# A change to a kernel

A Trainium2 kernel in raw Bass. Each change is traced through the code before it is run; then its result is given, and at the end why.

## The inputs

From the reference program:

~~~python
D_MODEL = 1024
BATCH = 1
SEQ = 1024
DEPTH = 1
DEC_BATCH = 8
DEC_SEQ = 16
PAST_LEN = 128
CHUNK = 64
Q_BLOCK = 128
HEAD_DIM = 64
SB_HEADS = 8
FOX_HEADS = 8
SB_WIDTH = SB_HEADS * HEAD_DIM
FOX_WIDTH = FOX_HEADS * HEAD_DIM
IN_WIDTH = 3 * SB_WIDTH + 3 * FOX_WIDTH + FOX_HEADS
N_GROUPS = 4
EXPERTS_PER_GROUP = 4
N_EXPERTS = N_GROUPS * EXPERTS_PER_GROUP
TOP_K = 2
EXPERT_HIDDEN = 256
N_MOD = 6
RMS_EPS = 1e-6
kernel_name = 'stickbreak_fox_hmoe_stream_step'
_drawn_inputs = setup_inputs
def setup_inputs(seed: int = 0) -> dict:
    key = jax.random.key(seed)
    ks = jax.random.split(key, 32)
    f32 = jnp.float32
    def nrm(k, shape, scale):
        return jax.random.normal(k, shape, f32) * scale
    d = D_MODEL
    return {
        'x_prompt': nrm(ks[0], (BATCH, SEQ, d), 1.0),
        'x_sample': nrm(ks[1], (DEC_BATCH, DEC_SEQ, d), 1.0),
        'cache_sb_k': nrm(ks[2], (DEPTH, DEC_BATCH, SB_HEADS, PAST_LEN, HEAD_DIM), 1.0),
        'cache_sb_v': nrm(ks[3], (DEPTH, DEC_BATCH, SB_HEADS, PAST_LEN, HEAD_DIM), 1.0),
        'cache_fox_k': nrm(ks[4], (DEPTH, DEC_BATCH, FOX_HEADS, PAST_LEN, HEAD_DIM), 1.0),
        'cache_fox_v': nrm(ks[5], (DEPTH, DEC_BATCH, FOX_HEADS, PAST_LEN, HEAD_DIM), 1.0),
        'cache_fox_logf': jax.nn.log_sigmoid(2.0 + nrm(ks[6], (DEPTH, DEC_BATCH, FOX_HEADS, PAST_LEN), 1.0)),
        'c_prompt': nrm(ks[7], (BATCH, d), 1.0),
        'c_sample': nrm(ks[8], (DEC_BATCH, d), 1.0),
        'w_ada': nrm(ks[9], (DEPTH, d, N_MOD * d), d ** -0.5),
        'b_ada': nrm(ks[10], (DEPTH, N_MOD * d), 0.01),
        'g_mix': 1.0 + nrm(ks[11], (DEPTH, d), 0.02),
        'w_in': nrm(ks[12], (DEPTH, d, IN_WIDTH), d ** -0.5),
        'b_f': 2.0 + nrm(ks[13], (DEPTH, FOX_HEADS), 0.1),
        'w_ba': nrm(ks[14], (DEPTH, SB_WIDTH, d), SB_WIDTH ** -0.5),
        'w_bb': nrm(ks[15], (DEPTH, FOX_WIDTH, d), FOX_WIDTH ** -0.5),
        'w_gate': nrm(ks[16], (DEPTH, d, 2 * d), d ** -0.5),
        'b_gate': nrm(ks[17], (DEPTH, 2 * d), 0.01),
        'w_out': nrm(ks[18], (DEPTH, d, d), d ** -0.5),
        'g_moe': 1.0 + nrm(ks[19], (DEPTH, d), 0.02),
        'w_rg': nrm(ks[20], (DEPTH, d, N_GROUPS), d ** -0.5),
        'b_rg': nrm(ks[21], (DEPTH, N_GROUPS), 0.01),
        'w_re': nrm(ks[22], (DEPTH, d, N_EXPERTS), d ** -0.5),
        'b_re': nrm(ks[23], (DEPTH, N_EXPERTS), 0.01),
        'w1': nrm(ks[24], (DEPTH, N_EXPERTS, d, EXPERT_HIDDEN), d ** -0.5),
        'w3': nrm(ks[25], (DEPTH, N_EXPERTS, d, EXPERT_HIDDEN), d ** -0.5),
        'w2': nrm(ks[26], (DEPTH, N_EXPERTS, EXPERT_HIDDEN, d), EXPERT_HIDDEN ** -0.5),
        'g_final': 1.0 + nrm(ks[27], (d,), 0.02),
    }
def setup_inputs(seed=0):
    import zlib
    import numpy as np
    out = dict(_drawn_inputs(seed))
    spreads = {}
    factors = {'b_gate': 22.662,
     'b_rg': 55.438,
     'b_re': 60.634,
     'g_final': 30.141,
     'g_mix': 2.779,
     'cache_fox_logf': 2.843,
     'g_moe': 3.749}
    for name, (base, spread) in spreads.items():
        noise = np.random.default_rng([zlib.crc32(name.encode()), seed]).standard_normal(out[name].shape)
        drawn = base * np.exp(spread * noise) if base else spread * noise
        out[name] = __import__('jax').numpy.asarray(drawn.astype(out[name].dtype))
    for name, factor in factors.items():
        out[name] = (out[name] * factor).astype(out[name].dtype)
    return out
~~~

## The kernel

This version passes the check below. Parts that the changes do not touch are left out, as marked.

~~~python
import concourse.bass as bass
from concourse import mybir
from contextlib import ExitStack
F32 = mybir.dt.float32
F32R = mybir.dt.float32r
BF16 = mybir.dt.bfloat16
I32 = mybir.dt.int32
ACT = mybir.ActivationFunctionType
ALU = mybir.AluOpType
AX = mybir.AxisListType.X
P = 128
D = 1024
KD = D // P
SEQ = 1024
NB, NQ, PAST = 8, 16, 128
T = SEQ + NB * NQ
TT = T // P
CH = 384
NC = T // CH
HD, H = 64, 8
PAIRS = H // 2
PASTS = NB * PAST
SB_Q, SB_K, SB_V = 0, 512, 1024
FX_Q, FX_K, FX_V, FX_F = 1536, 2048, 2560, 3072
NG, EG, NE, EH = 4, 4, 16, 256
SLOT_TILES = 33
SLOTS = SLOT_TILES * P
MASKED = -1.0e30
EPS = 1e-6
class Count:
    def __init__(self, sem, base=0):
        self.sem, self.base, self.n = sem, base, 0
    def inc(self, ins):
        ins.then_inc(self.sem, 1)
        self.n += 1
        return self.value()
    def value(self):
        return self.base + self.n
    def then_wait(self, eng, ins):
        eng.wait_ge(self.sem, self.inc(ins))
def program(nc, x_prompt, x_sample, cache_sb_k, cache_sb_v, cache_fox_k, cache_fox_v, cache_fox_logf,
            c_prompt, c_sample, w_ada, b_ada, g_mix, w_in, b_f, w_ba, w_bb, w_gate, b_gate, w_out,
# ... lines 43 to 45 left out
    ada_d = scratch("ada_d", (6, NB + 1, D))
    qkhi_d = scratch("qkhi_d", (2 * KD, P, T))
    qklo_d = scratch("qklo_d", (2 * KD, P, T))
    kchi_d = scratch("kchi_d", (KD, P, PASTS))
    kclo_d = scratch("kclo_d", (KD, P, PASTS))
    v_d = scratch("v_d", (T, D))
    F_d = scratch("F_d", (H, SEQ + PASTS + P))
    gate_d = scratch("gate_d", (2 * KD, P, T))
    x1_d = scratch("x1_d", (T, D))
    h2_d = scratch("h2_d", (T, D))
    moe_d = scratch("moe_d", (SLOTS, D))
    top = ExitStack()
    def holder(ctx, stage):
        taken = []
        def give_back():
            nc.clear_and_free_semaphores(taken)
            nc.all_engine_barrier()
        def sem(name):
            taken.append(nc.alloc_semaphore(f"{stage}_{name}"))
            return taken[-1]
        if stage != "all":
            ctx.callback(give_back)
        sb = lambda name, shape, dt=F32: ctx.enter_context(nc.sbuf_tensor(f"{stage}_{name}", shape, dt))
        return sb, sem
    with top:
        sb, sem = holder(top, "all")
        ident = sb("ident", [P, P])
        identb = sb("identb", [P, P], BF16)
        ones = sb("ones", [P, P])
        eps = sb("eps", [P, 1])
        vecT = sb("vecT", [P, 2 * KD])
        G = top.enter_context(nc.psum_tensor("G", [P, 6, 512], F32))
        TB = top.enter_context(nc.psum_tensor("TB", [P, 2, 512], F32))
        def stage_pre(hhi, hlo, chi, clo):
            ctx = ExitStack()
# ... lines 81 to 114 stand in the diff
                        r, half = GROUPS[c // 4]
                        if c >= 4:
                            sp.wait_ge(w_lo, c - 3)
                        col = r * D + half * 512
                        sp.dma_start(raw[c % 4][:], w_ada_v[:, 2 * (c % 4):2 * (c % 4) + 2, col:col + 512]).then_inc(w_in_[c % 4], 16)
                    def load_x(t):
                        src = x_prompt[0, t * P:(t + 1) * P, :] if t < TT - 1 else x_sample.rearrange("b i n -> (b i) n")
# ... lines 122 to 135 stand in the diff
                    step.inc(pool.memset(ident[:], 0.0))
                    step.inc(pool.memset(ones[:], 1.0))
                    step.then_wait(pool, pool.memset(eps[:], EPS))
# ... lines 139 to 243 stand in the diff
                            dve.wait_ge(chunk_done, c - 2)
# ... lines 245 to 285 stand in the diff
                sb, sem = holder(ctx, "proj")
                wraw = [sb(f"wraw{j}", [P, KD, P]) for j in range(3)]
                whi = [sb(f"whi{j}", [P, KD, P], F32R) for j in range(2)]
                wlo = [sb(f"wlo{j}", [P, KD, P], F32R) for j in range(2)]
                wvhi = sb("wvhi", [P, KD, 512], F32R)
                wvlo = sb("wvlo", [P, KD, 512], F32R)
                ohi = [sb(f"ohi{j}", [P, T], F32R) for j in range(2)]
                olo = [sb(f"olo{j}", [P, T], F32R) for j in range(2)]
                full = [sb(f"full{j}", [P, T]) for j in range(2)]
                tok = [sb(f"tok{j}", [P, 3 * 512]) for j in range(2)]
                cache = [sb(f"cache{j}", [P, NB, P]) for j in range(2)]
                chi = sb("chi", [P, PASTS], F32R)
                clo = sb("clo", [P, PASTS], F32R)
                bf = sb("bf", [H, 1])
                F = sb("F", [H, SEQ + PASTS + P])
                zero = sb("zero", [H, 1])
                z, e, cl = full[0][0:H, :], full[1][0:H, :], cache[0][0:H].rearrange("h b n -> h (b n)")
                NR = NB + 1
                w_in_ = [sem(f"w_in{j}") for j in range(3)]
                cache_in = [sem(f"cache_in{j}") for j in range(2)]
                bf_in, cl_in, padded = sem("bf_in"), sem("cl_in"), sem("padded")
                w_hi, w_lo, prod_done, ev_act, ev_dve, k_full = (sem("w_hi"), sem("w_lo"), sem("prod_done"), sem("ev_act"), sem("ev_dve"), sem("k_full"))
                k_turned, k_taken, c_turned, c_hi, c_lo = sem("k_turned"), sem("k_taken"), sem("c_turned"), sem("c_hi"), sem("c_lo")
                f_act, f_dve, e_ready, logf_ready, F_ready = sem("f_act"), sem("f_dve"), sem("e_ready"), sem("logf_ready"), sem("F_ready")
                o_out = [sem(f"o_out{j}") for j in range(2)]
                t_out = [sem(f"t_out{j}") for j in range(2)]
                g_out = [sem(f"g_out{j}") for j in range(2)]
                c_out, lf_out = sem("c_out"), sem("lf_out")
                a_in, a_out = [sem(f"a_in{j}") for j in range(2)], [sem(f"a_out{j}") for j in range(2)]
                a_step = sem("a_step")
                block = ctx.enter_context(nc.Block())
                w_v = w_in[0].rearrange("(k p) n -> p k n", p=P)
                wg_v = w_gate[0].rearrange("(k p) n -> p k n", p=P)
                qk = lambda p: [("q", 0, p), ("k", 0, p), ("q", 1, p), ("k", 1, p)]
                units = ([("f",)] + [("v", 0, c) for c in range(3)] + qk(0) + [("v", 1, c) for c in range(3)] +
# ... lines 321 to 326 left out
                def wide_chunk(src, col, c, last_use):
                    return (src[:, 2 * c:2 * c + 2, col:col + 512], wvhi[:, 2 * c:2 * c + 2, :].rearrange("p k n -> p (k n)"),
                            wvlo[:, 2 * c:2 * c + 2, :].rearrange("p k n -> p (k n)"), last_use)
                def add(step, chunk):
                    splits[step].append(len(chunks))
                    chunks.append(chunk)
                def add_col(step, u):
                    kind = units[u]
                    if kind[0] == "f":
                        src, m = w_v[:, :, FX_F:FX_F + H], 0
                    elif kind[0] == "g":
                        src, m = wg_v[:, :, kind[1] * P:(kind[1] + 1) * P], len(ring)
                    else:
                        col = {("q", 0): SB_Q, ("k", 0): SB_K, ("q", 1): FX_Q, ("k", 1): FX_K}[kind[0:2]] + kind[2] * P
                        src, m = w_v[:, :, col:col + P], len(ring)
# ... lines 342 to 344 left out
                    add(step, (src, whi[m % 2][:, :, 0:n], wlo[m % 2][:, :, 0:n], last_use))
                    need[u] = len(chunks)
                add_col(0, 0)
                for c in range(4):
                    add(0, wide_chunk(w_v, SB_V, c, None))
                for u in (1, 2, 3):
                    need[u] = len(chunks)
                for u in range(1, NU):
                    if units[u][0] not in "va":
                        add_col(u, u)
                    if FIRST_COL + 1 <= u < FIRST_COL + 5:
                        add(u, wide_chunk(w_v, FX_V, u - FIRST_COL - 1, FIRST_COL - 1))
# ... lines 357 to 359 left out
                    for ahead in (1, 0):
                        if u + ahead < NU and units[u + ahead][0] == "a":
                            _, r, half = units[u + ahead]
                            last_use = u + ahead - 3 if (r, half) != (2, 0) else FIRST_COL + 6
                            for c in (0, 1) if ahead else (2, 3):
                                add(u, wide_chunk(wa_v, r * D + half * 512, c, last_use))
# ... lines 366 to 376 left out
                V_STORES, K_STORES = lambda c: 16 * (1 + (3 if c < 2 else 2 + NB)), 16 * (2 + NB)
                t_bytes = [V_STORES(x[2]) if x[0] == "v" else K_STORES for x in units if x[0] in "vk"]
                t_before = [[sum(b for i, b in enumerate(t_bytes[:n]) if i % 2 == j) for n in range(len(t_bytes) + 1)] for j in range(2)]
                def banks(u):
                    return G[:, 3 * (u % 2):3 * (u % 2) + 3, :]
                def turned_k(m, part):
                    return (TB[:, 0, :], TB[:, 1, :], TB[:, 0, 0:P])[part]
                @block.gpsimd
                def _(pool):
                    pool.memset(whi[0][:].bitcast(F32), 0.0).then_inc(padded, 1)
                    pool.memset(wlo[0][:].bitcast(F32), 0.0).then_inc(padded, 1)
                    pool.memset(zero[:], 0.0).then_inc(padded, 1)
                @block.sync
                def _(sp):
                    def load(c):
                        if c >= 3:
                            sp.wait_ge(w_lo, c - 2)
                        src, hi, _, _ = chunks[c]
# ... lines 395 to 397 left out
                        sp.dma_start(dst, src).then_inc(w_in_[c % 3], 16)
                    def load_cache(c):
# ... lines 400 to 402 left out
                        src = (cache_fox_k if f else cache_sb_k)[0].rearrange("b h k d -> k h b d")
                        for h in range(2):
                            sp.dma_start(cache[c % 2][:, :, h * HD:(h + 1) * HD], src[:, 2 * p + h]).then_inc(cache_in[c % 2], 16)
                    def store(u):
                        kind = units[u]
                        if kind[0] == "f":
                            sp.wait_ge(logf_ready, 1)
                            sp.dma_start(lf_p[0, 0], z[:, 0:SEQ]).then_inc(lf_out, 16)
                            sp.dma_start(lf_s[0].rearrange("b h i -> h b i"), z[:, SEQ:T].rearrange("h (b i) -> h b i", i=NQ)).then_inc(lf_out, 16)
                            sp.wait_ge(F_ready, 1)
                            sp.dma_start(F_d, F[:]).then_inc(lf_out, 16)
                        elif kind[0] == "v":
# ... lines 415 to 420 left out
                            for i in range(3):
# ... lines 422 to 425 left out
                                else:
                                    for b in range(NB):
                                        sp.dma_start(o_s[0, b].rearrange("h q d -> q h d"),
                                                     tv[b * NQ:(b + 1) * NQ, i, :].rearrange("q (h d) -> q h d", d=HD)).then_inc(t_out[j], 16)
                        elif kind[0] in "qk":
# ... lines 431 to 435 left out
                        elif kind[0] == "a":
                            _, r, half = kind
                            sp.wait_ge(ev_dve, dve_n[u])
                            sp.dma_start(ada_d[r, :, half * 512:(half + 1) * 512], tok[a_n[u] % 2][0:NR, 0:512]).then_inc(a_out[a_n[u] % 2], 16)
# ... lines 440 to 443 left out
                    def store_k(u):
# ... lines 445 to 448 left out
                        kt = tok[j][:, 0:T].rearrange("p (t n) -> p t n", n=P)
# ... lines 450 to 452 left out
                        for b in range(NB):
                            sp.dma_start(o_s[0, b, 2 * p:2 * p + 2].rearrange("h q d -> q h d"),
                                         kt[b * NQ:(b + 1) * NQ, TT - 1, :].rearrange("q (h d) -> q h d", d=HD)).then_inc(t_out[j], 16)
                    def load_bias(u):
                        _, r, half = units[u]
# ... lines 458 to 463 left out
                        col = r * D + half * 512
                        sp.dma_start(stage[0:NR, 512:1024], b_ada[:, col:col + 512].to_broadcast([NR, 512])).then_inc(a_in[a_n[u] % 2], 16)
                        sp.dma_start(stage[0:NR, 1024:1536], g_moe[:, half * 512:(half + 1) * 512].to_broadcast([NR, 512])).then_inc(a_in[a_n[u] % 2], 16)
                    def store_cache(c):
                        sp.wait_ge(c_hi, c + 1)
                        sp.dma_start(kchi_d[c], chi[:].bitcast(F32)).then_inc(c_out, 16)
                        sp.wait_ge(c_lo, c + 1)
                        sp.dma_start(kclo_d[c], clo[:].bitcast(F32)).then_inc(c_out, 16)
# ... lines 472 to 502 left out
                def _(pe):
                    pe.wait_ge(padded, 3)
                    def turn_k(u, part):
# ... lines 506 to 512 left out
                        src = full[m % 2]
                        for b in range(4 * part, min(4 * part + 4, TT)):
                            x = pe.transpose(turned_k(m, part)[:, (b % 4) * P:(b % 4 + 1) * P], src[:, b * P:(b + 1) * P], ident[:])
                        x.then_inc(k_turned, 1)
                    def turn_cache(c):
# ... lines 518 to 520 left out
                        else:
                            pe.wait_ge(c_lo, c)
                        for b in range(NB):
                            x = pe.transpose(TB[:, b // 4, (b % 4) * P:(b % 4 + 1) * P], cache[c % 2][:, b, :], ident[:])
                        x.then_inc(c_turned, 1)
                    for u in range(NU):
                        kind = units[u]
                        g = 3 * (u % 2)
                        pe.wait_ge(w_lo, need[u])
# ... lines 530 to 533 left out
                        for k in range(KD):
                            if kind[0] == "v":
                                for i in range(3):
                                    t = 3 * kind[2] + i
                                    for q, (a, w) in enumerate(((hhi, wvhi), (hhi, wvlo), (hlo, wvhi))):
                                        m = pe.matmul(G[:, g + i, :], a[:, k, t * P:(t + 1) * P], w[:, k, :],
                                                      start=k == 0 and q == 0, stop=k == KD - 1 and q == 2)
                            elif kind[0] == "a":
                                for q, (a, w) in enumerate(((cshi, wvhi), (cshi, wvlo), (cslo, wvhi))):
                                    m = pe.matmul(G[:, g, :], a[:, k, :], w[:, k, :], start=k == 0 and q == 0, stop=k == KD - 1 and q == 2)
# ... lines 544 to 559 left out
                def _(act):
                    def high(c):
# ... lines 562 to 565 left out
                        src = wraw[c % 3][:, :, 0:H] if c == 0 else wraw[c % 3][:]
                        if len(hi.shape) == 2:
                            src = src.rearrange("p k n -> p (k n)")
                        act.activation(hi, src, ACT.Copy).then_inc(w_hi, 1)
                    act.wait_ge(padded, 3)
                    for u in range(NU):
# ... lines 572 to 578 left out
                        if c is not None:
# ... lines 580 to 582 left out
                            act.activation(chi[:].rearrange("p (c n) -> p c n", n=512), TB[:, 0:2, :], ACT.Copy).then_inc(c_hi, 1)
                        if kind[0] != "a":
                            act.wait_ge(prod_done, u + 1)
                        src = banks(u)[:, :, 0:CH]
                        three = lambda b: b[:].rearrange("p (c n) -> p c n", n=CH)
                        if kind[0] == "f":
# ... lines 589 to 593 left out
                            step.then_wait(act, act.activation(e, z, ACT.Abs))
                            step.then_wait(act, act.activation(e, e, ACT.Exp, scale=-1.0))
                            act.activation(e, e, ACT.Ln, bias=1.0).then_inc(e_ready, 1)
                        elif kind[0] == "v":
# ... lines 598 to 600 left out
                            act.activation(tok[n % 2][:].rearrange("p (c n) -> p c n", n=512), banks(u), ACT.Copy).then_inc(ev_act, 1)
                        elif kind[0] in "qk":
                            n = o_n[u] - 1
                            if kind[0] == "k":
# ... lines 605 to 609 left out
                                act.activation(three(full[m % 2]), src, ACT.Copy).then_inc(k_full, 1)
                            if n >= 2:
                                act.wait_ge(o_out[n % 2], 32 * (n // 2))
                            act.activation(three(ohi[n % 2]), src, ACT.Copy, scale=scale_of(kind)).then_inc(ev_act, 1)
                        elif kind[0] == "g":
# ... lines 615 to 620 left out
                            act.activation(three(full[j]), src, ACT.Sigmoid, bias=vecT[:, kind[1]:kind[1] + 1]).then_inc(ev_act, 1)
                @block.vector
                def _(dve):
                    def low(c):
                        _, hi, lo, last_use = chunks[c]
                        dve.wait_ge(w_hi, c + 1)
                        if last_use is not None:
                            dve.wait_ge(prod_done, last_use + 1)
                        src = wraw[c % 3][:, :, 0:H] if c == 0 else wraw[c % 3][:]
                        if len(hi.shape) == 2:
                            src = src.rearrange("p k n -> p (k n)")
                        dve.tensor_tensor(lo, src, hi.bitcast(F32), ALU.subtract).then_inc(w_lo, 1)
                    def forget():
                        step = Count(f_dve)
                        dve.wait_ge(e_ready, 1)
                        dve.scalar_tensor_tensor(z, z, 0.0, e, ALU.min, ALU.subtract).then_inc(logf_ready, 1)
# ... lines 637 to 640 left out
                        for b in range(NB):
                            lo, new = SEQ + b * PAST, SEQ + PASTS + b * NQ
                            step.then_wait(dve, dve.tensor_tensor_scan(F[:, lo:lo + PAST], cl[:, b * PAST:(b + 1) * PAST],
# ... lines 644 to 649 left out
                    for u in range(NU):
# ... lines 651 to 665 left out
                        if c is not None:
                            dve.wait_ge(c_hi, c + 1)
                            if c:
                                dve.wait_ge(c_out, 32 * c)
                            dve.tensor_tensor(clo[:].rearrange("p (c n) -> p c n", n=512), TB[:, 0:2, :],
                                              chi[:].bitcast(F32).rearrange("p (c n) -> p c n", n=512), ALU.subtract).then_inc(c_lo, 1)
                        if kind[0] == "f":
                            forget()
                        elif kind[0] in "qk":
# ... lines 675 to 679 left out
                            dve.scalar_tensor_tensor(three(olo[n % 2]), banks(u)[:, :, 0:CH], scale_of(kind), three(ohi[n % 2].bitcast(F32)),
                                                     ALU.mult, ALU.subtract).then_inc(ev_dve, 1)
                        elif kind[0] == "a":
                            _, r, half = kind
# ... lines 684 to 688 left out
                            ins = dve.tensor_tensor(st[:, 0:512], G[0:NR, 3 * (u % 2), :], st[:, 512:1024], ALU.add)
                            if r == 4:
                                ins.then_inc(a_step, 1)
                                dve.wait_ge(a_step, half + 1)
                                ins = dve.scalar_tensor_tensor(st[:, 0:512], st[:, 0:512], 1.0, st[:, 1024:1536], ALU.add, ALU.mult)
                            ins.then_inc(ev_dve, 1)
        def stage_items(yhi, ylo):
            ctx = ExitStack()
            with ctx:
                sb, sem = holder(ctx, "items")
                both = range(2)
# ... lines 700 to 718 left out
                qk_in = [sem(f"qk_in{f}") for f in both]
                v_in = [sem(f"v_in{f}") for f in both]
# ... lines 721 to 723 left out
                turned, t_taken, pv_done, y_hi, y_lo = sem("turned"), sem("t_taken"), sem("pv_done"), sem("y_hi"), sem("y_lo")
# ... lines 725 to 740 left out
                def _(pool):
# ... lines 742 to 748 left out
                    step.then_wait(pool, pool.memset(SC[:, SEQ:SEQ + 1], 1.0))
                    for f in both:
                        fill = -MASKED if f else MASKED
                        for m in (mdiag[f], mnew[f]):
                            step.then_wait(pool, pool.affine_select(out=m[:], in_=m[:], compare_op=ALU.is_ge, fill=fill, base=0 if f else -1,
                                                                    pattern=[[-1, P]], channel_multiplier=1))
                        v = mnew[f][:].rearrange("p (b i) -> p b i", i=NQ)
                        step.then_wait(pool, pool.affine_select(out=v, in_=v, compare_op=ALU.is_ge, fill=fill, base=0,
                                                                pattern=[[-NQ, NB], [0, NQ]], channel_multiplier=1))
                        step.then_wait(pool, pool.affine_select(out=v, in_=v, compare_op=ALU.is_ge, fill=fill, base=NQ - 1,
                                                                pattern=[[NQ, NB], [0, NQ]], channel_multiplier=-1))
                    def rest(n):
# ... lines 761 to 764 left out
                        pool.tensor_scalar(R[o % 2][:, 0:w], S[n % (AHEAD + 1)][:, 0:w], -1.0, 1.0, ALU.mult, ALU.add).then_inc(r_ready, 1)
                    def normalize(n):
                        s, w = S[n % (AHEAD + 1)], keys(n)
                        pool.wait_ge(inv_ready, n_fx[n + 1])
                        pool.tensor_scalar(s[:, 0:w], s[:, 0:w], ssum[:, n % (AHEAD + 1):n % (AHEAD + 1) + 1], None, ALU.mult).then_inc(fox_ready, 1)
# ... lines 770 to 775 left out
                def _(sp):
                    for k, (f, h) in enumerate(heads):
# ... lines 778 to 781 left out
                        for dst, src in ((qhi, qkhi_d), (qlo, qklo_d)):
                            for half in both:
                                sp.dma_start(dst[f][half * HD:(half + 1) * HD, :].bitcast(F32), src[q_row, a, :]).then_inc(qk_in[f], 16)
# ... lines 785 to 795 left out
                        if h % 2 == 0:
# ... lines 797 to 799 left out
                            src = (cache_fox_v if f else cache_sb_v)[0].rearrange("b h k d -> k h b d")
# ... lines 801 to 874 left out
                def _(act):
# ... lines 876 to 882 left out
                    def weigh(n):
                        w, s = keys(n), n % (AHEAD + 1)
                        src = G[:, slot(n):slot(n) + 2, :].rearrange("p c n -> p (c n)")[:, 0:w]
# ... lines 886 to 889 left out
                    def exponent(n):
                        w, s = keys(n), n % (AHEAD + 1)
                        act.wait_ge(min_ready, n_fx[n + 1])
                        act.activation(S[s][:, 0:w], S[s][:, 0:w], ACT.Exp, bias=mx[:, s:s + 1], scale=-1.0,
                                       accum_out=ssum[:, s:s + 1]).then_inc(exp_ready, 1)
# ... lines 895 to 920 left out
                def _(dve):
# ... lines 922 to 938 left out
                    def least(n):
                        f, h, t = items[n]
                        w, s = keys(n), n % (AHEAD + 1)
                        src = G[:, slot(n):slot(n) + 2, :].rearrange("p c n -> p (c n)")[:, 0:w]
# ... lines 943 to 950 left out
                    def invert(n):
                        s = n % (AHEAD + 1)
                        dve.wait_ge(exp_ready, n_fx[n + 1])
                        dve.reciprocal(ssum[:, s:s + 1], ssum[:, s:s + 1]).then_inc(inv_ready, 1)
# ... lines 955 to 973 left out
        def stage_merge(yhi, ylo, mhi, mlo, oraw):
            ctx = ExitStack()
            with ctx:
                sb, sem = holder(ctx, "merge")
                wraw = [sb(f"mraw{j}", [P, 4, P]) for j in range(4)]
                whi = [sb(f"mwhi{j}", [P, 4, P], F32R) for j in range(4)]
                wlo = [sb(f"mwlo{j}", [P, 4, P], F32R) for j in range(4)]
# ... lines 981 to 984 left out
                w_hi, w_lo, prod_done, m_ready, mix_ready, mix_hi, mix_lo = (sem("mw_hi"), sem("mw_lo"), sem("prod_done"), sem("m_ready"),
# ... lines 986 to 989 left out
                wide = lambda b: b[:].rearrange("p (c n) -> p c n", n=CH)
# ... lines 991 to 1068 left out
        def stage_tail(mhi, mlo, raw, slots, weights, tile_expert, tile_side, token):
            ctx = ExitStack()
            with ctx:
                sb, sem = holder(ctx, "tail")
                whi = sb("whi", [P, KD, D], F32R)
                wlo = sb("wlo", [P, KD, D], F32R)
# ... lines 1075 to 1081 left out
                ss = sb("ss", [P, TT])
                wr = sb("wr", [P, KD, NG + NE])
                bias = sb("bias", [P, NG + NE])
# ... lines 1085 to 1088 left out
                cols = sb("cols", [P, P])
# ... lines 1090 to 1110 left out
                w_hi, w_lo, prod_done, gated, x1_ready, squared, rooted, inverted, scaled, h2_ready = (
                    sem("w_hi"), sem("w_lo"), sem("prod_done"), sem("gated"), sem("x1_ready"), sem("squared"), sem("rooted"), sem("inverted"),
                    sem("scaled"), sem("h2_ready"))
# ... lines 1114 to 1121 left out
                late = lambda t: t // (TT - 1)
# ... lines 1123 to 1125 left out
                def _(sp):
# ... lines 1127 to 1129 left out
                    def load_x(t):
                        if t >= 3:
                            sp.wait_ge(x1_out[t % 3], 16 * (t // 3))
                        src = x_prompt[0, t * P:(t + 1) * P, :] if t < TT - 1 else x_sample.rearrange("b i n -> (b i) n")
                        sp.dma_start(x1[t % 3][:], src).then_inc(x_in[t % 3], 16)
# ... lines 1135 to 1170 left out
                def _(pool):
# ... lines 1172 to 1181 left out
                    step.inc(pool.affine_select(out=tri[:], in_=tri[:], compare_op=ALU.is_ge, fill=1.0, base=0,
                                                pattern=[[-1, P]], channel_multiplier=1))
# ... lines 1184 to 1231 left out
                def _(act):
# ... lines 1233 to 1236 left out
                    def root(t):
                        act.wait_ge(x1_ready, t + 1)
                        if t >= 2:
                            act.wait_ge(logits, t - 1)
                        act.activation(h2T[t % 2][:].rearrange("p k n -> p (k n)"), x1[t % 3][:], ACT.Square, accum_out=ss[:, t:t + 1]).then_inc(squared, 1)
                        act.wait_ge(squared, t + 1)
                        act.activation(ss[:, t:t + 1], ss[:, t:t + 1], ACT.Sqrt, bias=eps[:, 0:1], scale=1.0 / D).then_inc(rooted, 1)
# ... lines 1244 to 1364 left out
        def stage_experts(tile_expert, tile_side, tok):
            ctx = ExitStack()
            with ctx:
# ... lines 1368 to 1409 left out
                def half(b, c):
# ... lines 1411 to 1616 left out
                ss = sb("ss", [P, TT])
# ... lines 1618 to 1623 left out
                    sem("inverted"), sem("o_ready"))
# ... lines 1625 to 1661 left out
                    def root(t):
                        act.wait_ge(x2_ready, t + 1)
                        act.activation(sqd[:], x1[t % NBUF][:], ACT.Square, accum_out=ss[:, t:t + 1]).then_inc(squared, 1)
                        act.wait_ge(squared, t + 1)
                        act.activation(ss[:, t:t + 1], ss[:, t:t + 1], ACT.Sqrt, bias=eps[:, 0:1], scale=1.0 / D).then_inc(rooted, 1)
# ... lines 1667 to 1698 left out
        with nc.sbuf_tensor("cshi", [P, KD, P], F32R) as cshi, nc.sbuf_tensor("cslo", [P, KD, P], F32R) as cslo:
            with nc.sbuf_tensor("hhi", [P, KD, T], F32R) as hhi, nc.sbuf_tensor("hlo", [P, KD, T], F32R) as hlo:
# ... lines 1701 to 1707 left out
        with nc.sbuf_tensor("yhi", [P, KD, T], F32R, side="right") as yhi, nc.sbuf_tensor("ylo", [P, KD, T], F32R, side="right") as ylo:
# ... lines 1709 to 1737 left out
~~~

## The check

Each version is built for the chip and then run in the instruction-level simulator with its race detector on. The run must end, and the outputs must be finite and agree with the reference within bounds. A version can fail by a data race, a semaphore race, a deadlock, NaN or inf, wrong values, a read of memory that it has not written, or a refusal by the build. The simulator fills memory that was never written with NaN and refuses most reads of bytes that still belong to an earlier tile.

## Change 1, to the kernel above

~~~diff
--- before.py
+++ after.py
@@ -81,34 +81,37 @@
             with ctx:
                 sb, sem = holder(ctx, "pre")
                 NR = NB + 1
+                LO = 32
+                W = LO + NR
                 xrow = [sb(f"xrow{t}", [P, D]) for t in range(TT)]
+                xT = sb("xT", [P, KD, T])
                 raw = [sb(f"raw{j}", [P, 2, 512]) for j in range(4)]
                 whi = [sb(f"whi{j}", [P, 2, 512], F32R) for j in range(3)]
                 wlo = [sb(f"wlo{j}", [P, 2, 512], F32R) for j in range(3)]
-                rows = {(r, s): sb(f"row{r}{s}", [P, D]) for r in range(2) for s in range(2)}
+                both = sb("both", [P, KD, W], F32R)
                 crow = sb("crow", [NR, D])
                 csig = sb("csig", [NR, D])
-                ada = [sb(f"ada{j}", [NR, 512]) for j in range(2)]
-                brow = sb("brow", [NR, 2 * D])
-                grow = sb("grow", [NR, D])
-                vrow = sb("vrow", [2 * KD, P])
-                sel = [sb(f"sel{s}", [NR, P]) for s in range(2)]
-                junk = sb("junk", [P, D])
+                ada = [sb(f"ada{j}", [W, 512]) for j in range(2)]
+                adaT = sb("adaT", [P, 2, KD, NR])
+                NV = 2 * KD + 2 * KD + KD
+                vrow = sb("vrow", [NV, P])
+                vec = sb("vec", [P, 3 * KD])
                 ss = sb("ss", [P, TT])
                 c_in, small_in = sem("c_in"), sem("small_in")
                 x_in = [sem(f"x_in{t}") for t in range(TT)]
                 w_in_ = [sem(f"w_in{j}") for j in range(4)]
                 consts, c_sig, c_ready, c_turned, c_hi, c_lo = sem("consts"), sem("c_sig"), sem("c_ready"), sem("c_turned"), sem("c_hi"), sem("c_lo")
-                vec_turned, vec_ready = sem("vec_turned"), sem("vec_ready")
-                w_hi, w_lo, chunk_done, ada_ready, ada_step, spread, row_ready = (sem("w_hi"), sem("w_lo"), sem("chunk_done"), sem("ada_ready"),
-                                                                                  sem("ada_step"), sem("spread"), sem("row_ready"))
-                squared, rooted, inverted, scaled, shifted, turned, hi_ready, lo_ready = (
-                    sem("squared"), sem("rooted"), sem("inverted"), sem("scaled"), sem("shifted"), sem("turned"), sem("hi_ready"), sem("lo_ready"))
+                both_hi, both_lo, vec_turned, vec_ready = sem("both_hi"), sem("both_lo"), sem("vec_turned"), sem("vec_ready")
+                w_hi, w_lo, chunk_done, ada_row, ada_turned, ada_step, ada_ready = (
+                    sem("w_hi"), sem("w_lo"), sem("chunk_done"), sem("ada_row"), sem("ada_turned"), sem("ada_step"), sem("ada_ready"))
+                squared, rooted, inverted, scaled, turned, x_ready, late_step, late_ready, applied, hi_ready, lo_ready = (
+                    sem("squared"), sem("rooted"), sem("inverted"), sem("scaled"), sem("turned"), sem("x_ready"), sem("late_step"), sem("late_ready"),
+                    sem("applied"), sem("hi_ready"), sem("lo_ready"))
                 block = ctx.enter_context(nc.Block())
                 w_ada_v = w_ada[0].rearrange("(k p) n -> p k n", p=P)
-                GROUPS = [(1, 0), (1, 1), (0, 0), (0, 1)]
+                GROUPS = [(1, 0), (0, 0), (1, 1), (0, 1)]
                 NCH = 4 * len(GROUPS)
-                CONSTS = 3 + 2 + 2 + 1 + 1 + 2
+                CONSTS = 3 + 1 + 1 + 3
                 @block.sync
                 def _(sp):
                     def load_w(c):
@@ -122,14 +125,15 @@
                         sp.dma_start(xrow[t][:], src).then_inc(x_in[t], 16)
                     sp.dma_start(crow[0:1, :], c_prompt).then_inc(c_in, 16)
                     sp.dma_start(crow[1:NR, :], c_sample).then_inc(c_in, 16)
-                    sp.dma_start(brow[:], b_ada[:, 0:2 * D].to_broadcast([NR, 2 * D])).then_inc(small_in, 16)
-                    sp.dma_start(grow[:], g_mix.to_broadcast([NR, D])).then_inc(small_in, 16)
-                    sp.dma_start(vrow[:], b_gate[0].rearrange("(a n) -> a n", n=P)).then_inc(small_in, 16)
+                    sp.dma_start(vrow[0:2 * KD, :], b_gate[0].rearrange("(a n) -> a n", n=P)).then_inc(small_in, 16)
+                    sp.dma_start(vrow[2 * KD:4 * KD, :], b_ada[0, 0:2 * D].rearrange("(a n) -> a n", n=P)).then_inc(small_in, 16)
+                    sp.dma_start(vrow[4 * KD:NV, :], g_mix[0].rearrange("(a n) -> a n", n=P)).then_inc(small_in, 16)
+                    load_x(0)
+                    load_x(1)
                     for c in range(NCH):
                         load_w(c)
-                        if c >= 8:
-                            load_x(c - 8)
-                    load_x(TT - 1)
+                        if c % 2 == 1 and c // 2 + 2 < TT:
+                            load_x(c // 2 + 2)
                 @block.gpsimd
                 def _(pool):
                     step = Count(consts)
@@ -139,105 +143,111 @@
                     step.then_wait(pool, pool.affine_select(out=ident[:], in_=ident[:], compare_op=ALU.not_equal, fill=1.0, base=0,
                                                             pattern=[[-1, P]], channel_multiplier=1))
                     step.inc(pool.tensor_copy(identb[:], ident[:]))
+                    step.inc(pool.memset(both[:].bitcast(F32), 0.0))
                     step.inc(pool.memset(chi[:].bitcast(F32), 0.0))
-                    step.inc(pool.memset(clo[:].bitcast(F32), 0.0))
-                    step.inc(pool.memset(sel[0][:], 1.0))
-                    step.then_wait(pool, pool.memset(sel[1][:], 1.0))
-                    step.then_wait(pool, pool.affine_select(out=sel[0][:], in_=sel[0][:], compare_op=ALU.is_ge, fill=0.0, base=0,
-                                                            pattern=[[0, P]], channel_multiplier=-1))
-                    v = sel[1][:].rearrange("p (b i) -> p b i", i=NQ)
-                    step.then_wait(pool, pool.affine_select(out=v, in_=v, compare_op=ALU.is_equal, fill=0.0, base=-1,
-                                                            pattern=[[-1, NB], [0, NQ]], channel_multiplier=1))
-                    for t in range(TT):
-                        s = t // (TT - 1)
-                        if t == 0:
-                            pool.wait_ge(row_ready, 8)
-                        pool.wait_ge(scaled, t + 1)
-                        pool.tensor_tensor(xrow[t][:], xrow[t][:], rows[0, s][:], ALU.add).then_inc(shifted, 1)
+                    step.then_wait(pool, pool.memset(clo[:].bitcast(F32), 0.0))
                 @block.tensor
                 def _(pe):
                     pe.wait_ge(consts, CONSTS)
                     pe.wait_ge(c_ready, 1)
                     for k in range(KD):
-                        m = pe.transpose(TB[:, 0, k * 16:k * 16 + NR], csig[:, k * P:(k + 1) * P], ident[0:NR, 0:NR])
+                        m = pe.transpose(G[:, 4, k * 16:k * 16 + NR], csig[:, k * P:(k + 1) * P], ident[0:NR, 0:NR])
                     m.then_inc(c_turned, 1)
                     pe.wait_ge(small_in, 48)
-                    pe.transpose(TB[:, 1, 0:2 * KD], vrow[:, :], ident[0:2 * KD, 0:2 * KD]).then_inc(vec_turned, 1)
-                    def spread_row(n):
-                        pe.wait_ge(ada_ready, n + 1)
-                        for s in range(2):
-                            if n:
-                                pe.wait_ge(row_ready, 2 * (n - 1) + s + 1)
-                            pe.matmul(G[:, 4 + s, :], sel[s][:], ada[n % 2][:], start=True, stop=True).then_inc(spread, 1)
-                    pe.wait_ge(c_lo, 1)
-                    pe.wait_ge(vec_ready, 1)
+                    pe.transpose(G[:, 5, 0:NV], vrow[:, :], ident[0:NV, 0:NV]).then_inc(vec_turned, 1)
+                    def turn_x(t):
+                        pe.wait_ge(scaled, t + 1)
+                        if t >= 2:
+                            pe.wait_ge(x_ready, t - 1)
+                        for k in range(KD):
+                            m = pe.transpose(G[:, 2 * (t % 2) + k // 4, (k % 4) * P:(k % 4 + 1) * P], xrow[t][:, k * P:(k + 1) * P], ident[:])
+                        m.then_inc(turned, 1)
+                    def turn_ada(n):
+                        pe.wait_ge(ada_row, n + 1)
+                        if n == 0:
+                            pe.wait_ge(vec_ready, 2)
+                        if n >= 2:
+                            pe.wait_ge(ada_ready, n - 1)
+                        for j in range(4):
+                            m = pe.transpose(G[:, 4 + n % 2, j * 64:j * 64 + W], ada[n % 2][:, j * P:(j + 1) * P], ident[0:W, 0:W])
+                        m.then_inc(ada_turned, 1)
+                    pe.wait_ge(both_hi, 1)
+                    pe.wait_ge(both_lo, 1)
                     for c in range(NCH):
                         n = c // 4
                         pe.wait_ge(w_lo, c + 1)
                         if c % 4 == 0 and n >= 2:
-                            pe.wait_ge(ada_ready, n - 1)
+                            pe.wait_ge(ada_row, n - 1)
                         for kk in range(2):
                             k = 2 * (c % 4) + kk
-                            for q, (a, w) in enumerate(((chi, whi), (chi, wlo), (clo, whi))):
-                                m = pe.matmul(TB[:, n % 2, :], a[:, k, :], w[c % 3][:, kk, :], start=k == 0 and q == 0, stop=k == KD - 1 and q == 2)
+                            for q, w in enumerate((whi, wlo)):
+                                m = pe.matmul(TB[0:W, n % 2, :], both[:, k, :], w[c % 3][:, kk, :], start=k == 0 and q == 0, stop=k == KD - 1 and q == 1)
                         m.then_inc(chunk_done, 1)
+                        if c % 2 == 1:
+                            turn_x(c // 2)
                         if c % 4 == 1 and n:
-                            spread_row(n - 1)
-                    spread_row(len(GROUPS) - 1)
-                    for t in range(TT):
-                        pe.wait_ge(shifted, t + 1)
-                        if t >= 2:
-                            pe.wait_ge(hi_ready, t - 1)
-                            pe.wait_ge(lo_ready, t - 1)
-                        for k in range(KD):
-                            m = pe.transpose(G[:, 2 * (t % 2) + k // 4, (k % 4) * P:(k % 4 + 1) * P], xrow[t][:, k * P:(k + 1) * P], ident[:])
-                        m.then_inc(turned, 1)
+                            turn_ada(n - 1)
+                    turn_x(TT - 1)
+                    turn_ada(len(GROUPS) - 1)
                 def banks(t):
                     return G[:, 2 * (t % 2):2 * (t % 2) + 2, :].rearrange("p c (k n) -> p (c k) n", n=P)
+                c_cols = G[:, 4, 0:P].rearrange("p (k n) -> p k n", n=16)[:, :, 0:NR]
                 @block.scalar
                 def _(act):
                     act.wait_ge(c_in, 32)
                     act.activation(csig[:], crow[:], ACT.Sigmoid).then_inc(c_sig, 1)
                     act.wait_ge(consts, CONSTS)
                     act.wait_ge(c_turned, 1)
-                    act.activation(chi[:, :, 0:NR], TB[:, 0, 0:P].rearrange("p (k n) -> p k n", n=16)[:, :, 0:NR], ACT.Copy).then_inc(c_hi, 1)
+                    act.activation(chi[:, :, 0:NR], c_cols, ACT.Copy).then_inc(c_hi, 1)
+                    act.activation(both[:, :, 0:NR], c_cols, ACT.Copy).then_inc(both_hi, 1)
                     def high(c):
                         act.wait_ge(w_in_[c % 4], 16 * (c // 4 + 1))
                         if c >= 3:
                             act.wait_ge(chunk_done, c - 2)
                         act.activation(whi[c % 3][:], raw[c % 4][:], ACT.Copy).then_inc(w_hi, 1)
-                    def take_row(n):
-                        r, half = GROUPS[n]
-                        for s in range(2):
-                            act.wait_ge(spread, 2 * n + s + 1)
-                            act.activation(rows[r, s][:, half * 512:(half + 1) * 512], G[:, 4 + s, :], ACT.Copy).then_inc(row_ready, 1)
+                    def take_ada(n):
+                        act.wait_ge(chunk_done, 4 * n + 4)
+                        if n >= 2:
+                            act.wait_ge(ada_turned, n - 1)
+                        act.activation(ada[n % 2][:], TB[0:W, n % 2, :], ACT.Copy).then_inc(ada_row, 1)
                     def root(t):
                         act.wait_ge(x_in[t], 16)
-                        act.activation(junk[:], xrow[t][:], ACT.Square, accum_out=ss[:, t:t + 1]).then_inc(squared, 1)
+                        act.activation(hlo[:, 0, 0:D], xrow[t][:], ACT.Square, accum_out=ss[:, t:t + 1]).then_inc(squared, 1)
                         act.wait_ge(squared, t + 1)
                         act.activation(ss[:, t:t + 1], ss[:, t:t + 1], ACT.Sqrt, bias=eps[:, 0:1], scale=1.0 / D).then_inc(rooted, 1)
+                    def take_x(t):
+                        act.wait_ge(turned, t + 1)
+                        act.activation(xT[:, :, t * P:(t + 1) * P], banks(t), ACT.Copy).then_inc(x_ready, 1)
+                    root(0)
                     for c in range(NCH):
                         high(c)
-                        if c % 4 == 3 and c >= 7:
-                            take_row(c // 4 - 1)
-                    for t in range(3):
-                        root(t)
-                    take_row(len(GROUPS) - 1)
-                    for t in range(TT):
-                        if t + 3 < TT:
-                            root(t + 3)
-                        act.wait_ge(turned, t + 1)
-                        act.activation(hhi[:, :, t * P:(t + 1) * P], banks(t), ACT.Copy).then_inc(hi_ready, 1)
+                        if c % 2 == 0:
+                            root(c // 2 + 1)
+                        elif c >= 3:
+                            take_x(c // 2 - 1)
+                        if c % 4 == 0 and c:
+                            take_ada(c // 4 - 1)
+                    take_ada(len(GROUPS) - 1)
+                    take_x(TT - 2)
+                    take_x(TT - 1)
+                    for k in range(KD):
+                        act.wait_ge(ada_ready, 2 + 2 * (k // 4))
+                        act.activation(xT[:, k, 0:SEQ], xT[:, k, 0:SEQ], ACT.Identity, bias=adaT[:, 0, k, 0:1], scale=adaT[:, 1, k, 0:1]).then_inc(applied, 1)
+                        act.wait_ge(applied, k + 1)
+                        if k % 4 == 0:
+                            act.wait_ge(late_ready, k // 4 + 1)
+                        act.activation(hhi[:, k, :], xT[:, k, :], ACT.Copy).then_inc(hi_ready, 1)
                 @block.vector
                 def _(dve):
                     step = Count(ada_step)
                     dve.wait_ge(c_sig, 1)
                     dve.tensor_tensor(csig[:], csig[:], crow[:], ALU.mult).then_inc(c_ready, 1)
                     dve.wait_ge(c_hi, 1)
-                    dve.tensor_tensor(clo[:, :, 0:NR], TB[:, 0, 0:P].rearrange("p (k n) -> p k n", n=16)[:, :, 0:NR],
-                                      chi[:, :, 0:NR].bitcast(F32), ALU.subtract).then_inc(c_lo, 1)
+                    dve.tensor_tensor(clo[:, :, 0:NR], c_cols, chi[:, :, 0:NR].bitcast(F32), ALU.subtract).then_inc(c_lo, 1)
+                    dve.tensor_tensor(both[:, :, LO:W], c_cols, chi[:, :, 0:NR].bitcast(F32), ALU.subtract).then_inc(both_lo, 1)
                     dve.wait_ge(vec_turned, 1)
-                    dve.tensor_copy(vecT[:], TB[:, 1, 0:2 * KD]).then_inc(vec_ready, 1)
+                    dve.tensor_copy(vecT[:], G[:, 5, 0:2 * KD]).then_inc(vec_ready, 1)
+                    dve.tensor_copy(vec[:], G[:, 5, 2 * KD:NV]).then_inc(vec_ready, 1)
                     def low(c):
                         dve.wait_ge(w_hi, c + 1)
                         if c >= 3:
@@ -245,41 +255,43 @@
                         dve.tensor_tensor(wlo[c % 3][:], raw[c % 4][:], whi[c % 3][:].bitcast(F32), ALU.subtract).then_inc(w_lo, 1)
                     def finish(n):
                         r, half = GROUPS[n]
-                        col = slice(half * 512, (half + 1) * 512)
-                        dve.wait_ge(chunk_done, 4 * n + 4)
-                        if n >= 2:
-                            dve.wait_ge(spread, 2 * (n - 1))
-                        a, b = ada[n % 2], brow[:, r * D + half * 512:r * D + (half + 1) * 512]
+                        dve.wait_ge(ada_turned, n + 1)
+                        src = G[:, 4 + n % 2, 0:4 * 64].rearrange("p (k n) -> p k n", n=64)
+                        a = adaT[:, r, 4 * half:4 * half + 4, :]
+                        wide = [P, 4, NR]
+                        col = lambda first: vec[:, first + 4 * half:first + 4 * half + 4].unsqueeze(2).to_broadcast(wide)
+                        step.then_wait(dve, dve.tensor_tensor(a, src[:, :, 0:NR], col(r * KD), ALU.add))
                         if r == 0:
-                            dve.tensor_tensor(a[:], TB[0:NR, n % 2, :], b, ALU.add).then_inc(ada_ready, 1)
+                            dve.tensor_tensor(a, src[:, :, LO:W], a, ALU.add).then_inc(ada_ready, 1)
                         else:
-                            step.then_wait(dve, dve.tensor_tensor(a[:], TB[0:NR, n % 2, :], b, ALU.add))
-                            dve.scalar_tensor_tensor(a[:], a[:], 1.0, grow[:, col], ALU.add, ALU.mult).then_inc(ada_ready, 1)
-                    def invert(t):
+                            step.then_wait(dve, dve.tensor_tensor(a, src[:, :, LO:W], a, ALU.add))
+                            dve.scalar_tensor_tensor(a, a, 1.0, col(2 * KD), ALU.add, ALU.mult).then_inc(ada_ready, 1)
+                    def scale(t):
                         dve.wait_ge(rooted, t + 1)
                         dve.reciprocal(ss[:, t:t + 1], ss[:, t:t + 1]).then_inc(inverted, 1)
-                    def scale(t):
                         dve.wait_ge(inverted, t + 1)
-                        dve.scalar_tensor_tensor(xrow[t][:], xrow[t][:], ss[:, t:t + 1], rows[1, t // (TT - 1)][:], ALU.mult, ALU.mult).then_inc(scaled, 1)
-                    def low_h(t):
-                        dve.wait_ge(hi_ready, t + 1)
-                        dve.tensor_tensor(hlo[:, :, t * P:(t + 1) * P], banks(t), hhi[:, :, t * P:(t + 1) * P].bitcast(F32), ALU.subtract).then_inc(lo_ready, 1)
-                    dve.wait_ge(small_in, 48)
+                        dve.tensor_scalar(xrow[t][:], xrow[t][:], ss[:, t:t + 1], None, ALU.mult).then_inc(scaled, 1)
+                    def late(half):
+                        cols = xT[:, 4 * half:4 * half + 4, SEQ:T].rearrange("p k (b i) -> p k b i", i=NQ)
+                        of = lambda r: adaT[:, r, 4 * half:4 * half + 4, 1:NR].unsqueeze(3).to_broadcast([P, 4, NB, NQ])
+                        dve.wait_ge(ada_ready, 2 + 2 * half)
+                        dve.wait_ge(x_ready, TT)
+                        dve.tensor_tensor(cols, cols, of(1), ALU.mult).then_inc(late_step, 1)
+                        dve.wait_ge(late_step, half + 1)
+                        dve.tensor_tensor(cols, cols, of(0), ALU.add).then_inc(late_ready, 1)
                     for c in range(NCH):
                         low(c)
-                        if c % 4 == 1 and c >= 5:
+                        if c % 2 == 0:
+                            scale(c // 2)
+                        if c % 4 == 2 and c >= 6:
                             finish(c // 4 - 1)
+                    scale(TT - 1)
+                    late(0)
                     finish(len(GROUPS) - 1)
-                    for t in range(3):
-                        invert(t)
-                    dve.wait_ge(row_ready, 4)
-                    for t in range(TT + 2):
-                        if t < TT:
-                            scale(t)
-                        if t + 3 < TT:
-                            invert(t + 3)
-                        if t >= 2:
-                            low_h(t - 2)
+                    late(1)
+                    for k in range(KD):
+                        dve.wait_ge(hi_ready, k + 1)
+                        dve.tensor_tensor(hlo[:, k, :], xT[:, k, :], hhi[:, k, :].bitcast(F32), ALU.subtract).then_inc(lo_ready, 1)
         def stage_project(hhi, hlo, cshi, cslo):
             ctx = ExitStack()
             with ctx:
~~~

### Trace

1. Inventory, in diff order.
- Allocation: adds `LO` 32, `W` 41, `xT`, `both`, `adaT`, `vec`. `ada` becomes 41 rows and `vrow` 40. Drops `rows`, `brow`, `grow`, `sel`, `junk`. Semaphores are renamed, `GROUPS` is reordered, `CONSTS` is 8.
- sync: three loads into `vrow`. `load_x` is interleaved with `load_w`.
- gpsimd: memset of `both`; the selectors and the shift loop go.
- tensor: c transposes go to G bank 4 and vec transposes to G bank 5. `turn_x` uses G banks 0-3, `turn_ada` G banks 4-5, and products of `both` go to `TB[0:W, n % 2]`.
- scalar: two copies of `c_cols`, `take_ada`, `root` writing its squares to `hlo`, `take_x` into `xT`, then the modulation of `xT` and `hhi`.
- vector: `clo`, `both` low part, `vecT`, `vec`, `finish`, `scale`, `late`, then `hlo`.

2. Space per partition.
Stage: xrow 36864, xT 36864, raw 16384, whi and wlo 24576, both 1312, crow and csig 8192, ada 4096, adaT 576, vrow 512, vec 96, ss 36. That is 129508.
Outside it: hhi and hlo 73728, cshi and cslo 8192, and ident, identb, ones, eps, vecT 1348.
The total is 212776, against about 208 KiB. Rounding each tensor up to 64 bytes gives 212928. The sum fits narrowly, as far as the printed allocations show.

3. Constants. The increments are ident, ones, eps (3), affine_select (1), identb (1), and both, chi, clo (3): 8 in total, equal to `3 + 1 + 1 + 3`. The last one waits, and the other engines wait for all 8. The gap columns 9 to 31 of `both` are therefore zero before the matmuls.

4. Small vectors. `vrow` rows 0:16 hold b_gate, 16:32 hold b_ada (shift then scale), and 32:40 hold g_mix. Three loads give 48. After the transpose, `vec` columns 0:8 are the shift bias, 8:16 the scale bias and 16:24 g_mix. `col(r * KD)` and `col(2 * KD)` index these correctly.

5. Arithmetic. Rows 0:9 of TB are chi·(whi+wlo), and rows 32:41 are clo·(whi+wlo). `finish` adds both parts to the bias. Only a clo·wlo term is new, which improves precision. The stationary width is 41 in float32r; the Trainium skill speaks of float32r matmuls with partial widths under zero regions and gives no ban. The output starts at partition 0.

6. The first reads of `c_cols`. PE writes G bank 4 and increments `c_turned`. ACT then runs:
`act.activation(chi[:, :, 0:NR], c_cols, ACT.Copy).then_inc(c_hi, 1)`
`act.activation(both[:, :, 0:NR], c_cols, ACT.Copy).then_inc(both_hi, 1)`
DVE runs `dve.wait_ge(c_hi, 1)` and then the `clo` subtraction, which also reads `c_cols`. What keeps ACT's second read of bank 4 away from DVE's read? DVE waits only for the first copy, and `both_hi` is waited on only by PE. When `c_hi` reaches 1, ACT is starting the `both` copy as DVE starts on the same bank and all quadrants. The Trainium skill's page "PSUM — Partial Sum Buffer" says that ScalarE and VectorE reads of one bank and quadrant at once raise PSUM_COLLISION, reads against reads included. No printed wait separates the two. This is a PSUM bank conflict.

7. Reuse of banks 4 and 5. `turn_ada(0)` writes bank 4 after `both_hi`, `both_lo` and `vec_ready` 2. DVE's `clo` read precedes `both_lo` in its queue, and `vec_ready` comes later still. `turn_ada(1)` writes bank 5, already read by then. `turn_ada(2)` waits `ada_ready` 1. PE's writes into these banks are ordered after the readers.

8. The pipeline, for deadlock. At c=1 PE runs `turn_x(0)`, needing `scaled` 1: ACT ran `root(0)` early and DVE `scale(0)` at c=0. ACT at c=3 takes x 0. At c=4 ACT's `take_ada(0)` needs `chunk_done` 4, which PE reaches before `turn_x(1)`. PE at c=5 turns ada 0, and DVE's `finish(0)` at c=6 follows.
A middle trip, c=8: PE needs `ada_row` 1, already given.
At the end, `turn_x(8)` needs `x_ready` 7, from `take_x(6)` at c=15. `turn_ada(3)` needs `take_ada(3)`, which waits for `chunk_done` 16. `late(0)` waits `x_ready` 9, which does not depend on `finish(3)`. No cycle appears.

9. The modulation on ACT. After the loop ACT runs `take_x(7)` and `take_x(8)`. Then for k=0 it runs `act.wait_ge(ada_ready, 2 + 2 * (k // 4))` and an in-place activation on `xT[:, 0, 0:SEQ]`. Who orders this read after `take_x(7)` wrote columns 896:1024?
`ada_ready` 2 comes from `finish(1)` at c=10, long before. `take_x(8)` waited `turned` 9; behind it `turn_x(8)` needed `x_ready` 7, which means `take_x(6)` only. `scaled` 9 rests on `root(8)`, issued at c=14. `late_ready`, which does carry `x_ready` 9, is waited on only after this activation.
So the read and rewrite of `xT` follow an ACT write with no completion wait. The Trainium skill's page "VectorE: DVE Perf Modes" says issue order does not make a same-engine read after write safe, and gives a ScalarE operand example. Silicon may escape through the intervening `take_x(8)`, but no semaphore orders the pair. For k=1 onward, `late_ready` 1 covers it.

10. The rest. `hhi` for k reads `xT` after `applied` k+1 and `late_ready`. `late` touches columns SEQ:T only, disjoint from ACT's 0:SEQ. Half 0 uses groups 0 and 1 (`ada_ready` 2), half 1 waits for all four. `hlo` as a square dump is serialized by `squared`, and DVE overwrites it after `hi_ready`. Its bytes are never read as squares. The values come out as in the reference.

11. Weighing. Two unordered pairs stand: ACT and DVE together on G bank 4 at the start, on nearly every schedule, and ACT's `xT` read after its own unawaited write at the end. Both belong to the data-race class, and the bank 4 pair is met first. The tight space sum and the width of 41 are lesser risks of a build refusal. The forecast is a data race.

Verdict before the run: it fails with a data race (chance of passing: 12 in 100).

### Result

The version failed with a data race.

~~~text
PsumBankConflict: PSUM bank conflict (core 0): DVE READ(G) and the earlier Activation READ(G) both use PSUM bank 4, partitions 0-31, and nothing orders them: the earlier instruction is Activation instruction #3 and engine DVE is only synchronized with Activation instructions through #2.
Prior Instruction I-325 : ACT Activation out=[dt.float32r@pre_both_set:[[328, 128], [41, 8], [1, 9]]] in=[dt.float32@G_set+2048:[[3072, 128], [16, 8], [1, 9]], 0, 1, 0] func=ActivationFunctionType.Copy  update:S[pre_both_hi]++1
Current Instruction I-474 : DVE TensorTensor wait:S[pre_c_hi]>=1 out=[dt.float32r@cslo_set:[[1024, 128], [128, 8], [1, 9]]] in=[dt.float32@G_set+2048:[[3072, 128], [16, 8], [1, 9]], dt.float32@cshi_set:[[1024, 128], [128, 8], [1, 9]]] op=AluOpType.subtract  update:S[pre_c_lo]++1
~~~

## Trying a fix

Step 6 found this: DVE's I-474, released by `pre_c_hi`, knows Activation through #2, while I-325 is #3, both reading bank 4 of `G`. DVE must also await `both_hi`. The unawaited `take_x(7)` write of step 9 is mended too, with `x_ready`.

~~~diff
--- before.py
+++ after.py
@@ -231,4 +231,5 @@
                     take_x(TT - 2)
                     take_x(TT - 1)
+                    act.wait_ge(x_ready, TT)
                     for k in range(KD):
                         act.wait_ge(ada_ready, 2 + 2 * (k // 4))
@@ -244,4 +245,5 @@
                     dve.tensor_tensor(csig[:], csig[:], crow[:], ALU.mult).then_inc(c_ready, 1)
                     dve.wait_ge(c_hi, 1)
+                    dve.wait_ge(both_hi, 1)
                     dve.tensor_tensor(clo[:, :, 0:NR], c_cols, chi[:, :, 0:NR].bitcast(F32), ALU.subtract).then_inc(c_lo, 1)
                     dve.tensor_tensor(both[:, :, LO:W], c_cols, chi[:, :, 0:NR].bitcast(F32), ALU.subtract).then_inc(both_lo, 1)
~~~

`both_hi` rises only when Activation's second read of bank 4 is complete, so both DVE reads follow it. Nothing before that copy waits for DVE's subtraction, so no cycle forms. `x_ready` reaches `TT` with the nine `take_x` calls, all issued before the new wait. No space is added. The remaining risk is a later fault in the 41-column products or the broadcast operands of `late`, which the early stop hid; the traced order elsewhere holds. Chance of passing: 83 in 100.

The patched version passed the check.

The pass confirms the `both_hi` wait as a cure in the simulator; the patched version was not run on a chip. Given up is the overlap of the `both` copy with DVE's `clo` subtraction, which the bank forbids. "DVE must also await `both_hi`" is too strong: incrementing `c_hi` on the second copy would order them too. The `x_ready` wait also covers `take_x(8)`, whose columns the k=0 activation does not read, and no run tested it alone.

## Why change 1 failed

The deciding rule is on the Trainium skill's page "PSUM — Partial Sum Buffer": two engines on one bank and quadrant collide, reads against reads included. In the older code ACT read the transposed c columns once, and `c_hi` covered that read. By that page a chip would be harmed as well, if the reads overlap: a PSUM_COLLISION error, and colliding readers mostly get wrong data. No chip run is shown.

The trace in hindsight. The forecast was right, and step 6 decided it. Step 3 overstates one point: only PE and ACT wait for `consts`, while DVE comes after it through `c_hi`; its conclusion holds. The recount agrees: 129508 bytes for the stage and 212776 in all, 8 constants, and `x_ready` 7 as the limit before `turn_x(8)`.

Step 9's second fault is not in the message. The patched version awaits `x_ready` there, so it does not have that fault; whether the checker would have reported it was not run. The pass settles the doubts over space and the width of 41 for the build and the simulator only.

To carry over. When a change adds a second read of a PSUM bank on one engine, check that another engine's accesses to the same bank and quadrant are ordered before or after each of those reads, not only the first, even where all of them are reads.
